# Forget-gate branch projection: the value weights in full-width chunks, with the gate-vector sums and the output banks rescheduled

A Trainium2 kernel in Tile, reviewed for correctness before it was run.

## The reference

~~~python
import math
import jax, jax.numpy as jnp
from jax import lax
import numpy as np
D_MODEL = 1024
BATCH = 1
SEQ = 1024
DEPTH = 1
CHUNK = 64
Q_BLOCK = 128
N_HEADS_A = 8
NOPE_DIM = 64
ROPE_DIM = 32
V_DIM_A = 64
Q_LORA = 384
KV_LORA = 256
N_HEADS_B = 8
HEAD_DIM_B = 64
WIDTH_A = N_HEADS_A * V_DIM_A
WIDTH_B = N_HEADS_B * HEAD_DIM_B
ROPE_THETA = 10000.0
EPS = 1e-6
SPLITS = (Q_LORA, KV_LORA, ROPE_DIM, WIDTH_A, WIDTH_B, WIDTH_B, WIDTH_B,
          N_HEADS_B, WIDTH_B, D_MODEL, D_MODEL)
D_IN = sum(SPLITS)
kernel_name = "hybrid_mla_fox_gated_block"
def rms_norm(x, w):
    xf = x.astype(jnp.float32)
    y = xf * lax.rsqrt(jnp.mean(xf * xf, axis=-1, keepdims=True) + EPS)
    return (y * w.astype(jnp.float32)).astype(x.dtype)
def rope_angles(positions):
    inv_freq = ROPE_THETA ** (-jnp.arange(0, ROPE_DIM, 2, dtype=jnp.float32) / ROPE_DIM)
    ang = positions.astype(jnp.float32)[..., None] * inv_freq
    return jnp.cos(ang), jnp.sin(ang)
def apply_rope(x, cos, sin):
    x1, x2 = jnp.split(x.astype(jnp.float32), 2, axis=-1)
    y = jnp.concatenate([x1 * cos - x2 * sin, x2 * cos + x1 * sin], axis=-1)
    return y.astype(x.dtype)
def chunk_causal_mask(lo, hi):
    qp = lo + jnp.arange(Q_BLOCK)
    kp = jnp.arange(hi)
    return (kp[None, :] // CHUNK) <= (qp[:, None] // CHUNK)
def mla_attention(q_nope, q_rope, k_nope, k_rope, v):
    seq = q_nope.shape[1]
    scale = 1.0 / math.sqrt(NOPE_DIM + ROPE_DIM)
    outs = []
    for i in range(seq // Q_BLOCK):
        lo, hi = i * Q_BLOCK, (i + 1) * Q_BLOCK
        s = (jnp.einsum('bqhd,bkhd->bhqk', q_nope[:, lo:hi], k_nope[:, :hi],
                        preferred_element_type=jnp.float32)
             + jnp.einsum('bqhr,bkr->bhqk', q_rope[:, lo:hi], k_rope[:, :hi],
                          preferred_element_type=jnp.float32)) * scale
        s = jnp.where(chunk_causal_mask(lo, hi), s, -jnp.inf)
        p = jax.nn.softmax(s, axis=-1).astype(v.dtype)
        outs.append(jnp.einsum('bhqk,bkhd->bqhd', p, v[:, :hi]))
    return jnp.concatenate(outs, axis=1)
def fox_attention(q, k, v, log_f):
    seq = q.shape[1]
    scale = 1.0 / math.sqrt(HEAD_DIM_B)
    cum = jnp.swapaxes(jnp.cumsum(log_f, axis=1), 1, 2)
    outs = []
    for i in range(seq // Q_BLOCK):
        lo, hi = i * Q_BLOCK, (i + 1) * Q_BLOCK
        s = jnp.einsum('bqhd,bkhd->bhqk', q[:, lo:hi], k[:, :hi],
                       preferred_element_type=jnp.float32) * scale
        s = s + (cum[:, :, lo:hi, None] - cum[:, :, None, :hi])
        qp = lo + jnp.arange(Q_BLOCK)
        kp = jnp.arange(hi)
        s = jnp.where(kp[None, :] <= qp[:, None], s, -jnp.inf)
        p = jax.nn.softmax(s, axis=-1).astype(v.dtype)
        outs.append(jnp.einsum('bhqk,bkhd->bqhd', p, v[:, :hi]))
    return jnp.concatenate(outs, axis=1)
def setup_inputs(seed: int = 0) -> dict:
    key = jax.random.key(seed)
    ks = jax.random.split(key, 24)
    f32 = jnp.float32
    nrm = lambda k, shape, s: jax.random.normal(k, shape, f32) * s
    gain = lambda k, n: 1.0 + 0.05 * jax.random.normal(k, (DEPTH, n), f32)
    x = jax.random.normal(ks[0], (BATCH, SEQ, D_MODEL), f32)
    c = jax.random.normal(ks[1], (BATCH, D_MODEL), f32)
    offset = jax.random.randint(ks[2], (BATCH, 1), 0, 4096, dtype=jnp.int32)
    positions = offset + jnp.arange(SEQ, dtype=jnp.int32)[None, :]
    return {
        "x": x,
        "c": c,
        "positions": positions,
        "w_ada": nrm(ks[3], (DEPTH, D_MODEL, 3 * D_MODEL), 0.5 * D_MODEL ** -0.5),
        "b_ada": nrm(ks[4], (DEPTH, 3 * D_MODEL), 0.02),
        "norm_w": gain(ks[5], D_MODEL),
        "w_in": nrm(ks[6], (DEPTH, D_MODEL, D_IN), D_MODEL ** -0.5),
        "b_f": jax.random.uniform(ks[7], (DEPTH, N_HEADS_B), f32, 1.0, 5.0),
        "q_lora_norm_w": gain(ks[8], Q_LORA),
        "kv_lora_norm_w": gain(ks[9], KV_LORA),
        "w_uq": nrm(ks[10], (DEPTH, Q_LORA, N_HEADS_A * (NOPE_DIM + ROPE_DIM)), Q_LORA ** -0.5),
        "w_ukv": nrm(ks[11], (DEPTH, KV_LORA, N_HEADS_A * (NOPE_DIM + V_DIM_A)), KV_LORA ** -0.5),
        "qn_nope_a": gain(ks[12], NOPE_DIM),
        "qn_rope_a": gain(ks[13], ROPE_DIM),
        "kn_nope_a": gain(ks[14], NOPE_DIM),
        "kn_rope_a": gain(ks[15], ROPE_DIM),
        "qn_b": gain(ks[16], HEAD_DIM_B),
        "kn_b": gain(ks[17], HEAD_DIM_B),
        "w_branch_a": nrm(ks[18], (DEPTH, WIDTH_A, D_MODEL), WIDTH_A ** -0.5),
        "w_branch_b": nrm(ks[19], (DEPTH, WIDTH_B, D_MODEL), WIDTH_B ** -0.5),
        "w_out": nrm(ks[20], (DEPTH, D_MODEL, D_MODEL), D_MODEL ** -0.5),
    }
def reference(x, c, positions, w_ada, b_ada, norm_w, w_in, b_f, q_lora_norm_w,
              kv_lora_norm_w, w_uq, w_ukv, qn_nope_a, qn_rope_a, kn_nope_a,
              kn_rope_a, qn_b, kn_b, w_branch_a, w_branch_b, w_out):
    B, S, _ = x.shape
    cos, sin = rope_angles(positions)
    split_points = np.cumsum(SPLITS)[:-1].tolist()
    for l in range(DEPTH):
        ada = c @ w_ada[l] + b_ada[l]
        shift, scale, gate = jnp.split(ada, 3, axis=-1)
        h = rms_norm(x, norm_w[l]) * (1.0 + scale[:, None, :]) + shift[:, None, :]
        proj = h @ w_in[l]
        (cq, ckv, k_rope, gate_a, q_b, k_b, v_b, f_b, gate_b,
         mg_a, mg_b) = jnp.split(proj, split_points, axis=-1)
        q = (rms_norm(cq, q_lora_norm_w[l]) @ w_uq[l]).reshape(B, S, N_HEADS_A, NOPE_DIM + ROPE_DIM)
        q_nope, q_rope = q[..., :NOPE_DIM], q[..., NOPE_DIM:]
        kv = (rms_norm(ckv, kv_lora_norm_w[l]) @ w_ukv[l]).reshape(B, S, N_HEADS_A, NOPE_DIM + V_DIM_A)
        k_nope, v_a = kv[..., :NOPE_DIM], kv[..., NOPE_DIM:]
        q_nope = rms_norm(q_nope, qn_nope_a[l])
        q_rope = apply_rope(rms_norm(q_rope, qn_rope_a[l]), cos[:, :, None, :], sin[:, :, None, :])
        k_nope = rms_norm(k_nope, kn_nope_a[l])
        k_rope = apply_rope(rms_norm(k_rope, kn_rope_a[l]), cos, sin)
        o_a = mla_attention(q_nope, q_rope, k_nope, k_rope, v_a).reshape(B, S, WIDTH_A)
        y_a = o_a * jax.nn.silu(gate_a)
        qb = rms_norm(q_b.reshape(B, S, N_HEADS_B, HEAD_DIM_B), qn_b[l])
        kb = rms_norm(k_b.reshape(B, S, N_HEADS_B, HEAD_DIM_B), kn_b[l])
        vb = v_b.reshape(B, S, N_HEADS_B, HEAD_DIM_B)
        log_f = jax.nn.log_sigmoid(f_b.astype(jnp.float32) + b_f[l].astype(jnp.float32))
        o_b = fox_attention(qb, kb, vb, log_f).reshape(B, S, WIDTH_B)
        y_b = o_b * jax.nn.silu(gate_b)
        merged = (jax.nn.sigmoid(mg_a) * (y_a @ w_branch_a[l])
                  + jax.nn.sigmoid(mg_b) * (y_b @ w_branch_b[l]))
        x = x + gate[:, None, :] * (merged @ w_out[l])
    return x
_drawn_inputs = setup_inputs
def setup_inputs(seed=0):
    import zlib
    import numpy as np
    out = dict(_drawn_inputs(seed))
    spreads = {}
    factors = {'b_ada': 5.072,
     'norm_w': 4.421,
     'q_lora_norm_w': 8.0,
     'kv_lora_norm_w': 8.0,
     'w_uq': 3.202,
     'qn_nope_a': 8.0,
     'qn_rope_a': 8.0,
     'kn_nope_a': 8.0,
     'kn_rope_a': 8.0,
     'qn_b': 8.0,
     'kn_b': 8.0}
    for name, (base, spread) in spreads.items():
        noise = np.random.default_rng([zlib.crc32(name.encode()), seed]).standard_normal(out[name].shape)
        drawn = base * np.exp(spread * noise) if base else spread * noise
        out[name] = __import__('jax').numpy.asarray(drawn.astype(out[name].dtype))
    for name, factor in factors.items():
        out[name] = (out[name] * factor).astype(out[name].dtype)
    return out
~~~

## The kernel before

This version passed the check below.

Parts that the change does not touch are left out, as marked.

~~~python
from collections import deque
from contextlib import ExitStack
import numpy as np
import concourse.bass as bass
import concourse.bacc as bacc
import concourse.tile as tile
from concourse import mybir
from concourse.bass_utils import run_bass_kernel_spmd
F32 = mybir.dt.float32
F32R = mybir.dt.float32r
BF16 = mybir.dt.bfloat16
I32 = mybir.dt.int32
AF = mybir.ActivationFunctionType
ALU = mybir.AluOpType
AX = mybir.AxisListType
PSUM = bass.MemoryType.PSUM
P = 128
S = 1024
D = 1024
KT = 8
ST = 8
H = 8
EPS = 1e-6
NEG = -1.0e30
MAGIC = 12582912.0
# ... lines 26 to 34 left out
class Slots:
# ... lines 36 to 44 left out
    def get(self, shape, dtype, name):
# ... lines 46 to 50 left out
        t = self.pools[tag].tile([P, self.width], dtype, tag=tag, name=f"{name}_{tag}_{self.n}")[0:shape[0], 0:n]
# ... lines 52 to 60 left out
class Net:
    STEP = 2490.0
# ... lines 63 to 66 left out
    def rsqrt(self, ssq, n, count, tag, between=iter(())):
        nc, pool = self.nc, self.sp
        v, y, a = (pool.tile([P, 32], F32, tag=f"rs_{q}", name=f"{q}_{tag}", bufs=2)[:, 0:n] for q in "vya")
# ... lines 70 to 78 left out
        return y
    def load_w(self, src, shape, name):
        raw = self.U.get(shape, F32, f"raw_{name}")
        self.nc.sync.dma_start(raw, src)
        return raw
    def split(self, raw, name, scale=None, engine=None):
        nc = self.nc
        engine = engine or nc.vector
# ... lines 87 to 100 left out
        return hi, lo
    def mm(self, out, l, r, start, stop):
        n = int(np.prod(r.shape[1:]))
        self.pe_time += max(4 * n / 2.4, 213.0) if r.dtype == F32 else n / 2.4 + 2
# ... lines 105 to 112 left out
    def bank(self, tag, name):
        pool = self.ps2 if tag in "sng" else self.ps
        return pool.tile([P, 1024 if tag == "s" else 512], F32, tag=tag, bufs=self.bufs[tag], name=name)
    def fill_to(self, t):
        while self.fill is not None and self.pe_time < t and self.pe_time >= self.fill_from:
            r = next(self.fill, None)
            if r is None:
                self.fill = None
            elif r == "wait":
                return
            elif r:
                self.fill_from = self.pe_time + (r if len(self.fbanks) == 1 else 0.0)
    def consts(self):
# ... lines 126 to 129 left out
        self.ident = cp.tile([P, P], F32, name="ident")
        nc.sync.dma_start(self.ident, t["ident"])
        self.vec = cp.tile([P, t["vec"].shape[1]], F32, name="vec")
        nc.sync.dma_start(self.vec, t["vec"])
        self.misc_raw = self.Hs.get([P, 512], F32, "misc")
        self.pos = cp.tile([P, ST], I32, name="pos")
        self.ones = cp.tile([P, 1], F32, name="ones")
        nc.gpsimd.memset(self.ones, 1.0)
        self.eps = cp.tile([P, 1], F32, name="eps")
# ... lines 139 to 152 left out
        self.b1 = cp.tile([P, KT], F32, name="b1")
        nc.vector.tensor_scalar(out=self.b1, in0=self.b_scale, scalar1=1.0, scalar2=None, op0=ALU.add)
        self.vqa = cp.tile([P, 1], F32, name="vqa")
        nc.vector.tensor_scalar(out=self.vqa, in0=self.vqa_raw, scalar1=float(96.0 ** -0.5), scalar2=None, op0=ALU.mult)
        self.vqb = cp.tile([P, 1], F32, name="vqb")
        nc.vector.tensor_scalar(out=self.vqb, in0=self.vqb_raw, scalar1=0.125, scalar2=None, op0=ALU.mult)
        self.maskb = cp.tile([P, P], BF16, name="maskb")
# ... lines 160 to 208 left out
    def phase0(self):
# ... lines 210 to 214 left out
        self.gs = gs = self.sp.tile([P, KT, 2], F32, name="gs")
        acc = self.sp.tile([P, KT, 2], F32, name="ada")
        ssq = self.sp.tile([P, ST], F32, name="xssq")
# ... lines 218 to 223 left out
        def load(kt):
            wada[kt] = [U.get([P, D], F32, f"wada{kt}{e}") for e in range(2)]
            for e in range(2):
                nc.sync.dma_start(wada[kt][e], t["w_ada"][kt][:, e])
        def load_cq(gi, half=None):
            if not half:
                cqw.append(U.get([P, 2, 424], F32, f"raw_cq{gi}"))
# ... lines 231 to 236 left out
        def scale(pair):
            a, b = pair
            v, y, q = (self.sp.tile([P, 32], F32, tag=f"rs_{n}", name=f"{n}_x{a}", bufs=2)[:, 0:2] for n in "vya")
# ... lines 240 to 263 left out
        def evac(st, engines="aa"):
            cols = slice(st * P, (st + 1) * P)
            for j, e in enumerate(engines):
                src = pts[st][j].rearrange("p (k c) -> p k c", k=4)
                (nc.scalar.copy if e == "a" else nc.vector.tensor_copy)(xT[:, 4 * j:4 * j + 4, cols], src)
        def ada_rows(kt, bank):
            b = self.bank(bank, f"pada{kt}")
            for e in range(2):
# ... lines 272 to 307 left out
        self.gcol = self.sp.tile([P, 8], F32, name="gcol")
# ... lines 309 to 319 left out
        root = self.sp.tile([P, 1], F32, name="root")
# ... lines 321 to 433 left out
    def lat_raw(self, lat, st, count=1):
        g, per = st // 4, 2 if lat == "cq" else 4
        if (lat, g) not in self.lssq:
            self.lssq[lat, g] = self.sp.tile([P, 4], F32, tag=f"{lat}ssq", bufs=2, name=f"{lat}ssq{g}")
# ... lines 438 to 463 left out
    def latents(self):
# ... lines 465 to 475 left out
        self.kr = self.sp.tile([P, ST, 32], F32, name="kr_raw")
        self.z = self.sp.tile([P, H, ST], F32, name="z")
# ... lines 478 to 550 left out
    def krope(self):
# ... lines 552 to 555 left out
        ssq = sp.tile([P, ST], F32, name="kr_ssq")
# ... lines 557 to 577 left out
    def forget(self):
# ... lines 579 to 608 left out
        off = self.sp.tile([n, 1], F32, name="fg_off")
# ... lines 610 to 623 left out
    def g2q(self, sp):
        nc, U = self.nc, self.U
        cqh, cql = self.lat["cq"]
        ssq = self.sp.tile([P, 48], F32, tag="qssq", bufs=1, name=f"qssq{sp}")
        s2 = self.sp.tile([P, 32], F32, tag="qss2", bufs=1, name=f"qss2{sp}")
        raws = []
        for e in range(2):
# ... lines 631 to 640 left out
            nc.scalar.activation(q[:, 0:768], raw, AF.Square)
            nc.vector.reduce_sum(ssq[:, 24 * e:24 * e + 24], q[:, 0:768].rearrange("p (h d) -> p h d", d=32), axis=AX.X)
            if e == 0:
                self.fill_to(self.pe_time + 3000)
        s3 = ssq.rearrange("p (e h) -> p e h", e=2)
        t3 = s2.rearrange("p (e h) -> p e h", e=2)
        for e in range(2):
            n3 = s3[:, e, 0:16].rearrange("p (h c) -> p h c", c=2)
            nc.vector.tensor_tensor(out=t3[:, e, 0:8], in0=n3[:, :, 0], in1=n3[:, :, 1], op=ALU.add)
            nc.vector.tensor_scalar(out=t3[:, e, 8:16], in0=s3[:, e, 16:24], scalar1=2.0, scalar2=None, op0=ALU.mult)
        r2 = self.rsqrt(s2, 32, 64, f"g2_{sp}")
        items = []
        for e in range(2):
            st, raw, r = 2 * sp + e, raws[e], r2[:, 16 * e:16 * e + 16]
# ... lines 655 to 657 left out
            nc.vector.tensor_tensor(out=xr, in0=qr,
                                    in1=r[:, 8:16].unsqueeze(2).broadcast_to([P, H, 32]), op=ALU.mult)
            nc.vector.tensor_tensor(out=qn, in0=qn,
                                    in1=r[:, 0:8].unsqueeze(2).broadcast_to([P, H, 64]), op=ALU.mult)
            g = nc.gpsimd
            C = self.tab_q[0][:, st].unsqueeze(1).broadcast_to([P, H, 32])
            Sn = self.tab_q[1][:, st].unsqueeze(1).broadcast_to([P, H, 32])
            g.tensor_tensor(out=t2[:, :, 0:16], in0=xr[:, :, 16:32], in1=Sn[:, :, 0:16], op=ALU.mult)
            g.tensor_tensor(out=t2[:, :, 16:32], in0=xr[:, :, 0:16], in1=Sn[:, :, 16:32], op=ALU.mult)
            g.tensor_tensor(out=xr, in0=xr, in1=C, op=ALU.mult)
            g.tensor_tensor(out=qr, in0=xr, in1=t2, op=ALU.add)
            self.Hs.put(work)
            items.append((self.qa_d[st], raw[:, 0:512], (U, raw)))
        def turned():
            pt = self.bank("t", f"qrt{sp}")
            for g in range(2):
                for e in range(2):
                    self.transpose(pt[:, (2 * g + e) * P:(2 * g + e + 1) * P], raws[e][:, 512 + g * P:512 + (g + 1) * P])
            hl = U.get([P, 2, 512], F32R, f"qrT{sp}")
            hi, lo = hl[:, 0], hl[:, 1]
            nc.scalar.copy(hi, pt)
            nc.vector.tensor_tensor(out=lo, in0=pt, in1=hi.bitcast(F32), op=ALU.subtract)
            return [(self.qr_d[j, :, :, sp * 256:(sp + 1) * 256].rearrange("g p c -> p g c"),
                     x.bitcast(F32).rearrange("p (g c) -> p g c", g=2), (U, hl) if j else None) for j, x in enumerate((hi, lo))]
        self.store(turned, *items)
    def store(self, *items):
        more = []
        for x in self.pending:
            if callable(x):
                more += x()
                continue
            dst, src, slot = x
            self.nc.sync.dma_start(dst, src)
            if slot:
                slot[0].put(slot[1])
        self.pending = (*more, *items)
    def g2k(self, sp):
        nc, U = self.nc, self.U
        ckh, ckl = self.lat["ckv"]
        ssq = self.sp.tile([P, 16], F32, tag="kssq", bufs=1, name=f"kssq{sp}")
        raws, items = [], []
        for e in range(2):
            st = 2 * sp + e
            sl = slice(st * P, (st + 1) * P)
            kv = self.bank("s", f"kv{st}")
            for i in range(2):
                for k in range(2):
                    self.mm3(kv[:, i * 512:(i + 1) * 512], ckh[k][:, sl], ckl[k][:, sl],
                             self.uk[i][0][:, k], self.uk[i][1][:, k], k == 0, k == 1)
            raw = self.Hs.get([P, H, 64], F32, f"kraw{st}")
            raws.append(raw)
            nc.scalar.copy(raw, kv[:, 0:512].rearrange("p (h d) -> p h d", d=64))
            v3 = kv[:, 512:1024].rearrange("p (h d) -> p h d", d=64)
            vhl = U.get([P, H, P], F32R, f"vhl{st}")
            nc.scalar.copy(vhl[:, :, 0:64], v3)
            nc.vector.tensor_tensor(out=vhl[:, :, 64:128], in0=v3, in1=vhl[:, :, 0:64].bitcast(F32), op=ALU.subtract)
            sq = kv[:, 0:512].rearrange("p (h d) -> p h d", d=64)
            nc.scalar.activation(sq, raw, AF.Square)
            nc.vector.reduce_sum(ssq[:, 8 * e:8 * e + 8], sq, axis=AX.X)
            items.append((self.va_d[st], vhl.bitcast(F32), (U, vhl)))
            if e == 0:
                self.fill_to(self.pe_time + 2500)
        r2 = self.rsqrt(ssq, 16, 64, f"g2k_{sp}")
        for e in range(2):
            st, raw, r = 2 * sp + e, raws[e], r2[:, 8 * e:8 * e + 8]
            nc.vector.tensor_tensor(out=raw, in0=raw, in1=r.unsqueeze(2).broadcast_to([P, H, 64]), op=ALU.mult)
            items.append((self.ka_d[st], raw.rearrange("p h d -> p (h d)"), (self.Hs, raw)))
        self.store(*items)
    def g1b(self, hook):
        nc, t, U, Hs = self.nc, self.t, self.U, self.Hs
        w = {}
        def load(ci):
            if ci < 6:
                w[ci] = [self.load_w(t["w_b"][ci, :, 4 * e:4 * e + 4], [P, 4, 256], f"b{ci}_{e}") for e in range(2)]
        load(0)
        yield False
        w[0] = [self.split(x, f"b0_{e}") for e, x in enumerate(w[0])]
        yield False
        for ci in range(6):
            kind, half = ci // 2, ci % 2
            for sp in range(4):
                if sp == 0:
                    load(ci + 1)
                if sp in (1, 2) and ci < 5:
                    w[ci + 1][sp - 1] = self.split(w[ci + 1][sp - 1], f"b{ci + 1}_{sp - 1}")
                if ci == 5 and sp in (0, 2):
                    hook()
                acc = self.fbank(f"b{ci}_{sp}")
                for i in range(2):
                    st = 2 * sp + i
                    sl = slice(st * P, (st + 1) * P)
                    for kt in range(KT):
                        wh, wl = w[ci][kt // 4]
                        for e, (a, b) in enumerate(((self.hT_hi, wh), (self.hT_hi, wl), (self.hT_lo, wh))):
                            self.mm(acc[:, i * 256:(i + 1) * 256], a[:, kt, sl], b[:, kt % 4],
                                    kt == 0 and e == 0, kt == KT - 1 and e == 2)
                            if e == 2 and kt % 2 and (i, kt) != (1, KT - 1):
                                yield False
                a3 = acc.rearrange("p (g d) -> p g d", d=64)
                if kind == 2:
                    vhl = U.get([P, 8, P], F32R, f"bv{ci}_{sp}")
                    nc.scalar.copy(vhl[:, :, 0:64], a3)
                    nc.vector.tensor_tensor(out=vhl[:, :, 64:128], in0=a3, in1=vhl[:, :, 0:64].bitcast(F32), op=ALU.subtract)
                    self.store_b((self.vb_d[2 * sp:2 * sp + 2, :, half * 4:half * 4 + 4].rearrange("s p h d -> p s h d"),
                                  vhl.bitcast(F32).rearrange("p (s h) d -> p s h d", s=2), (U, vhl)))
                else:
                    o = Hs.get([P, 8, 64], F32, f"bo{ci}_{sp}")
                    sq = Hs.get([P, 8, 64], F32, f"bsq{ci}_{sp}")
                    nc.scalar.copy(o, a3)
                    nc.scalar.activation(sq, o, AF.Square)
                    if sp == 0:
                        ssq = self.sp.tile([P, 32], F32, tag="bssq", bufs=2, name=f"bssq{ci}")
                        outs = []
                    nc.vector.reduce_sum(ssq[:, 8 * sp:8 * sp + 8], sq, axis=AX.X)
                    Hs.put(sq)
                    self.store_b()
                    outs.append(o)
                    if sp == 3:
                        r = self.rsqrt(ssq, 32, 64, f"b{ci}_{sp}")
                        dst = (self.qb_d, self.kb_d)[kind]
                        items = []
                        for j, o in enumerate(outs):
                            nc.vector.tensor_tensor(out=o, in0=o, op=ALU.mult,
                                                    in1=r[:, 8 * j:8 * j + 8].unsqueeze(2).broadcast_to([P, 8, 64]))
                            items.append((dst[2 * j:2 * j + 2, :, half * 256:half * 256 + 256].rearrange("s p c -> p s c"),
                                          o.rearrange("p (s h) d -> p s (h d)", s=2), (Hs, o)))
                        self.store_b(*items)
                if sp == 3:
                    for pair in w.pop(ci):
                        U.put(*pair)
                if (ci, sp) == (5, 3):
                    self.store_b()
                    self.g1b_done = True
                yield 1000.0
    def store_b(self, *items):
        for dst, src, slot in self.pending_b:
            self.nc.sync.dma_start(dst, src)
            slot[0].put(slot[1])
        self.pending_b = items
    def gate_load(self, chs):
        for ch in chs:
            self.wg[ch] = self.load_w(self.t["w_gate"][ch], [P, D], f"wg{ch}")
    def gate_sum(self, chs):
        nc = self.nc
        for ch in chs:
            w = self.wg.pop(ch)
            nc.vector.scalar_tensor_tensor(out=w, in0=w, scalar=1.0, in1=self.cb, op0=ALU.mult, op1=ALU.mult,
                                           accum_out=self.gcol[:, ch:ch + 1])
            self.U.put(w)
    def gate_row(self):
        nc = self.nc
        nc.vector.tensor_tensor(out=self.gcol, in0=self.gcol, in1=self.b_gate, op=ALU.add)
        pg = self.bank("t", "pgT")
        self.transpose(pg[0:8, 0:P], self.gcol)
        row = self.Hs.get([8, P], F32, "grow")
        nc.vector.tensor_scalar(out=row, in0=pg[0:8, 0:P], scalar1=0.25, scalar2=None, op0=ALU.mult)
        nc.sync.dma_start(self.gate_d.rearrange("o (c p) -> (o c) p", c=8), row)
        self.Hs.put(row)
    def fbank(self, name):
        self.fturn += 1
        return self.bank(self.fbanks[self.fturn % len(self.fbanks)], name)
    def fillers(self):
        nc, t, U, Hs = self.nc, self.t, self.U, self.Hs
        chunks = [("t", c) for p in range(8) for c in (p, 8 + 2 * p, 9 + 2 * p)]
        chunks += [(0, d) for d in range(4)] + [(1, d) for d in range(4)]
        w, mg = {}, {}
        def load(k):
            if k < len(chunks):
                kind, c = chunks[k]
                src = t["w_t"][c] if kind == "t" else t["w_br"][kind, c]
                w[k] = self.load_w(src, [P, KT, P], f"f{k}")
        def units(k):
            kind, c = chunks[k]
            return [("t", c, 0, sh) for sh in range(2)] if kind == "t" else [
                (kind, 2 * c + e, e, sh) for e in range(2) for sh in range(2)]
        def load_mg(u):
            if u[0] != "t":
                br, dt, _, sh = u
                mg[br, dt, sh] = m = Hs.get([P, 512], F32, f"mg{br}{dt}{sh}")
                nc.sync.dma_start(m, self.mg_d[8 * br + dt][:, sh * 512:(sh + 1) * 512])
        todo = [(k, u) for k in range(len(chunks)) for u in units(k)]
        def first():
            if 0 in w:
                w[0] = self.split(w[0], "f0")
            else:
                load(0)
        low, mA = [], {}
        yield from self.g1b(first)
        for pos, (k, u) in enumerate(todo):
            kind, c, e, sh = u
            start = pos == 0 or todo[pos - 1][0] != k
            last = pos + 1 == len(todo) or todo[pos + 1][0] != k
            if kind == 0 and start and c == 0:
                while not all(isinstance(self.y.get(kk), tuple) for kk in range(4)):
                    yield "wait"
            if start:
                load(k + 1)
            if pos + 1 < len(todo):
                load_mg(todo[pos + 1][1])
            if (last if kind == "t" else (e, sh) == (0, 1)) and k + 1 < len(chunks):
                w[k + 1] = self.split(w[k + 1], f"f{k + 1}")
            wh, wl = w[k]
            sl = slice(sh * 512, (sh + 1) * 512)
            acc = self.fbank(f"f{k}_{sh}{e}")
            if kind == "t":
                ops = [(a[:, kt], b[:, kt, sl]) for kt in range(KT)
                       for a, b in ((wh, self.hT_hi), (wh, self.hT_lo), (wl, self.hT_hi))]
            else:
                ops = [(kk, a, b) for kk in range(4) for a, b in ((wh, 0), (wh, 1), (wl, 0))]
            for i, op in enumerate(ops):
                if kind != "t":
                    kk, a, b = op
                    while not isinstance(self.y.get(4 * kind + kk), tuple):
                        yield "wait"
                    op = a[:, 4 * e + kk], self.y[4 * kind + kk][b][:, sl]
                self.mm(acc, *op, i == 0, i == len(ops) - 1)
                if i < len(ops) - 1:
                    yield False
            if kind == "t":
                th = Hs.get([P, 512], F32, f"th{k}{sh}")
                nc.scalar.activation(th, acc, AF.Tanh, scale=0.5)
                if c < 8:
                    if sh == 0:
                        self.gates[c] = U.get([P, S], F32, f"gate{c}")
                    nc.vector.scalar_tensor_tensor(out=self.gates[c][:, sl], in0=th, scalar=1.0, in1=acc,
                                                   op0=ALU.add, op1=ALU.mult)
                    Hs.put(th)
                else:
                    self.store_b((self.mg_d[c - 8][:, sl], th, (Hs, th)))
            else:
                m = mg.pop((kind, c, sh))
                if kind == 0:
                    if sh == 0:
                        mA[c] = U.get([P, S], F32, f"mA{c}")
                    nc.vector.scalar_tensor_tensor(out=mA[c][:, sl], in0=m, scalar=1.0, in1=acc, op0=ALU.add, op1=ALU.mult)
                else:
                    mf = mA[c][:, sl]
                    nc.vector.scalar_tensor_tensor(out=m, in0=m, scalar=1.0, in1=acc, op0=ALU.add, op1=ALU.mult)
                    nc.vector.tensor_tensor(out=mf, in0=mf, in1=m, op=ALU.add)
                    nc.scalar.copy(self.hT_hi[:, c, sl], mf)
# ... lines 898 to 1024 left out
    def scores(self, n, i):
# ... lines 1026 to 1028 left out
        w = (i + 1) * P
        s = self.bank("n" if i < 4 else "s", f"s{n}_{i}")
        n0 = w if w <= 512 else (w // 2 + 127) // 128 * 128
        base = 0 if w <= 512 else 512 - n0
        segs = [(0, n0), (n0, w)][:1 if w <= 512 else 2]
        ql = slice(i * P, (i + 1) * P)
        for pi, (qq, kk) in enumerate(passes):
            for a, b in segs:
                last = pi == len(passes) - 1
                self.mm(s[:, base + a:base + b], qq[:, ql], kk[:, a:b], pi == 0, last)
        if i == 7:
            self.U.put(*self.qk.pop(n))
        sv = s[:, base:base + w]
        if br == "b":
# ... lines 1043 to 1045 left out
        nm = pa.tile([P, 1], F32, tag="nm", bufs=4, name=f"nm{n}_{i}")
        nc.vector.tensor_reduce(out=nm, in_=sv, axis=AX.X, op=ALU.max, negate=True)
        p = self.Hs.get([P, 512], F32, f"p{n}_{i}") if i < 4 else self.U.get([P, S], F32, f"p{n}_{i}")
        self.p[n, i] = p
        def finish():
            sm = pa.tile([P, 1], F32, tag="sm", bufs=4, name=f"sm{n}_{i}")
            nc.scalar.activation(p[:, 0:w], sv, AF.Exp, bias=nm, accum_out=sm)
            yield
            rs = pa.tile([P, 1], F32, tag="rs", bufs=4, name=f"rs{n}_{i}")
# ... lines 1055 to 1058 left out
    def turn(self, n, g, j):
        nc, pa = self.nc, self.sp
        i0 = max(j - 4 * g, 0)
        c0 = i0 * P
        pt = self.bank("t", f"pt{n}_{g}{j}")
        for i in range(i0, 4):
            self.transpose(pt[:, i * P:(i + 1) * P], self.p[n, 4 * g + i][:, j * P:(j + 1) * P])
        if j >= 4 * g:
            (self.U if g else self.Hs).put(self.p.pop((n, j)))
        pp = self.U.get([P, 2, 512], F32R, f"pp{n}_{g}{j}")
        ph, pl = pp[:, 0], pp[:, 1]
        nc.scalar.copy(ph[:, c0:], pt[:, c0:])
        nc.vector.tensor_tensor(out=pl[:, c0:], in0=pt[:, c0:], in1=ph[:, c0:].bitcast(F32), op=ALU.subtract)
        def product():
            v = self.v[n]
            if j == 0:
                self.o = self.bank("o", f"o{n}_{g}")
            o = self.o
            self.U.put(pp)
            if j < 4 * g + 3:
                self.mm(o[:, c0:], v[:, j], ph[:, c0:], j == 0, False)
                self.mm(o[0:64, c0:], v[:, j, 0:64], pl[:, c0:], False, False)
                return
            self.mm(o[0:64, c0:], v[:, j, 0:64], pl[:, c0:], False, False)
            self.mm(o[:, c0:], v[:, j], ph[:, c0:], False, True)
            if g:
                self.U.put(v)
            tmp = self.Hs.get([P, 512], F32, f"otmp{n}_{g}")
            nc.scalar.copy(tmp[0:64], o[64:128])
            if n % 2 == 0 and g == 0:
                self.opair = self.U.get([P, S], F32, f"op{n}")
            r0 = (n % 2) * 64
            sl = slice(g * 512, (g + 1) * 512)
            op = self.opair[:, sl]
            nc.vector.tensor_tensor(out=op[r0:r0 + 64], in0=o[0:64], in1=tmp[0:64], op=ALU.add)
            self.Hs.put(tmp)
            if n % 2 == 1:
                br, h = self.seq[n]
                gate = self.gates[n // 2]
                if n < 15:
                    nc.gpsimd.tensor_tensor(out=op, in0=op, in1=gate[:, sl], op=ALU.mult)
                    nc.sync.dma_start((self.ya_d if br == "a" else self.yb_d)[h // 2, :, sl], op)
                    if g:
                        self.U.put(self.opair, gate)
                elif g == 0:
                    nc.gpsimd.tensor_tensor(out=op, in0=op, in1=gate[:, sl], op=ALU.mult)
                else:
                    nc.vector.tensor_tensor(out=op, in0=op, in1=gate[:, sl], op=ALU.mult)
                    self.y[7] = hi, lo = self.U.get([P, S], F32R, "yhi7"), self.U.get([P, S], F32R, "ylo7")
                    for e in range(2):
                        sl = slice(512 * e, 512 * e + 512)
                        op = self.opair[:, sl]
                        nc.scalar.copy(hi[:, sl], op)
                        nc.vector.tensor_tensor(out=lo[:, sl], in0=op, in1=hi[:, sl].bitcast(F32), op=ALU.subtract)
                    self.U.put(self.opair, gate)
        return product
    def attention(self):
        N = len(self.seq)
        preps = {n: self.prep_a(n) if n < 8 else self.prep_b(n) for n in range(0, N, 2)}
        parts = {}
        for n in range(2, N, 2):
            for at in ((n - 2, 0), (n - 2, 3), (n - 2, 5), (n - 2, 6), (n - 2, 10), (n - 1, 3)):
                parts[at] = n
        finish, queue = None, []
        next(preps[0])
        self.fill_to(self.pe_time + 10000)
        self.load_v(0)
        self.gate_sum(range(4, 8))
        self.U.put(self.cb)
        for _ in range(5):
            next(preps[0])
            self.fill_to(self.pe_time + 1500)
        for c, i in enumerate((0, 4, 1, 5, 2, 3, 6)):
            if c == 3:
                self.load_v(1)
            if c == 4:
                while not self.g1b_done:
                    next(self.fill)
                self.fbanks = "fg"
            if finish:
                next(finish)
            f = self.scores(0, i)
            if finish:
                next(finish)
            finish = f
            self.fill_to(self.pe_time + 1500)
        due = self.pe_time
        ahead = {1: (0, 7), 2: (1, 0), 4: (1, 1), 6: (1, 2), 8: (1, 3), 7: (1, 4), 9: (1, 5), 11: (1, 6)}
        for n in range(N):
            for k in range(12):
# ... lines 1149 to 1154 left out
                if (n, k) in parts:
                    next(preps[parts[n, k]])
                if k in ahead and n + ahead[k][0] < N:
                    finish = self.scores(n + ahead[k][0], ahead[k][1])
                if last:
                    next(last)
                if k == 2 and 0 < n < N - 1:
                    self.load_v(n + 1)
                for at, call, a in self.extra:
# ... lines 1164 to 1166 left out
                if k not in (1, 5):
                    while queue:
                        queue.pop(0)()
                self.fill_to(due)
                queue.append(pr)
        queue.pop(0)()
    def output(self):
        nc, t, Hs, U = self.nc, self.t, self.Hs, self.U
        gbc = U.get([P, D], F32, "gbc")
        nc.sync.dma_start(gbc, self.gate_d.broadcast_to([P, D]))
        xt = {}
        def load(u):
# ... lines 1179 to 1183 left out
        for u in range(2 * ST):
            c, st = divmod(u, ST)
            if u + 3 < 2 * ST:
                load(u + 3)
            if c == 0 and 2 <= st < 6:
                self.w_out_split(1, st - 2)
            sl = slice(st * P, (st + 1) * P)
            ot = Hs.get([P, 512], F32, f"ot{u}")
            x, n = xt.pop(u), 2 if u == 2 * ST - 1 else 1
            for e in range(n):
                ls = slice(e * 512 // n, (e + 1) * 512 // n)
                cs = slice(c * 512 + ls.start, c * 512 + ls.stop)
                acc = self.bank("ttof"[(u + e) % 4], f"out{u}{e}")[:, ls]
                for k in range(KT):
                    wh, wl = self.wo[c][k // 2]
                    self.mm3(acc, self.hT_hi[:, k, sl], self.hT_lo[:, k, sl], wh[:, k % 2, ls], wl[:, k % 2, ls],
                             k == 0, k == KT - 1)
                nc.vector.tensor_tensor(out=ot[:, ls], in0=acc, in1=gbc[:, cs], op=ALU.mult)
                nc.vector.tensor_tensor(out=ot[:, ls], in0=ot[:, ls], in1=x[:, ls], op=ALU.add)
                nc.sync.dma_start(t["out"][st * P:(st + 1) * P, cs], ot[:, ls])
            Hs.put(ot, x)
    def build(self):
        ctx, tc, t, nc = self.ctx, self.tc, self.t, self.nc
        dp = ctx.enter_context(tc.tile_pool(name="dr", bufs=1, space=bass.MemoryType.DRAM))
        self.qa_d = dp.tile([ST, P, 512], F32, name="qa_d")
        self.ka_d = dp.tile([ST, P, 512], F32, name="ka_d")
        self.qr_d = dp.tile([2, 2, P, S], F32, name="qr_d")
        self.kr_d = dp.tile([2, 32, S], F32, name="kr_d")
        self.va_d = dp.tile([ST, P, H, P], F32, name="va_d")
        self.qb_d = dp.tile([ST, P, 512], F32, name="qb_d")
        self.kb_d = dp.tile([ST, P, 512], F32, name="kb_d")
        self.vb_d = dp.tile([ST, P, H, P], F32, name="vb_d")
        self.bq_d = dp.tile([H, 4, S], F32, name="bq_d")
        self.bk_d = dp.tile([H, 4, S], F32, name="bk_d")
        self.gate_d = dp.tile([1, D], F32, name="gate_d")
        self.ya_d = dp.tile([4, P, S], F32, name="ya_d")
        self.yb_d = dp.tile([4, P, S], F32, name="yb_d")
        self.mg_d = dp.tile([16, P, S], F32, name="mg_d")
        self.ps = ctx.enter_context(tc.tile_pool(name="ps", bufs=1, space=PSUM))
        self.bufs = {"s": 2, "t": 2, "o": 1, "f": 1, "n": 1, "g": 1}
        self.cp = self.sp = ctx.enter_context(tc.tile_pool(name="small", bufs=1))
        hp = ctx.enter_context(tc.tile_pool(name="hp", bufs=1))
        self.hT_hi = hp.tile([P, KT, S], F32R, name="hT_hi")
        self.hT_lo = hp.tile([P, KT, S], F32R, name="hT_lo")
        self.U = Slots(hp, "u", 21, 1024)
        self.Hs = Slots(hp, "h", 11, 512)
        self.fill = None
        self.fbanks, self.fturn, self.g1b_done = "fo", 0, False
        self.pending, self.pending_b = (), ()
        self.seq = [("a", h) for h in range(H)] + [("b", h) for h in range(H)]
        self.passes, self.qk, self.v, self.p, self.gates, self.y, self.wo = {}, {}, {}, {}, {}, {}, {}
        self.extra = []
# ... lines 1236 to 1241 left out
        with tc.manual_schedule():
            with tc.tile_pool(name="ps2a", bufs=1, space=PSUM) as self.ps2:
                self.consts()
                with tc.tile_pool(name="xp", bufs=1) as xp:
                    self.xT = xp.tile([P, KT, S], F32, name="xT")
                    self.phase0()
                self.U.add(ctx.enter_context(tc.tile_pool(name="up", bufs=1)), 8)
# ... lines 1249 to 1258 left out
                for hi, lo in self.uq + list(zip(*self.lat["cq"])):
                    self.U.put(hi, lo)
                uk = [self.load_w(t["w_ukv"][:, :, i * 512:(i + 1) * 512], [P, 2, 512], f"ukv{i}") for i in range(2)]
                self.fill_to(self.pe_time + 5000)
                self.Hs.put(self.tabs[0])
                self.uk = [self.split(w, f"ukv{i}", scale=self.lkv) for i, w in enumerate(uk)]
                self.fill_to(self.pe_time + 6000)
                next(fg, None)
                self.cb = self.U.get([P, D], F32, "cb2")
                nc.sync.dma_start(self.cb, t["c_row"].broadcast_to([P, D]))
                self.gate_load((0, 1))
                for sp in range(4):
                    self.g2k(sp)
                    if sp < 2:
                        self.gate_sum((2 * sp, 2 * sp + 1))
                    if sp < 3:
                        self.gate_load((2 * sp + 2, 2 * sp + 3))
                    self.fill_to(self.pe_time + 6500)
                self.store()
                for hi, lo in self.uk + list(zip(*self.lat["ckv"])):
                    self.U.put(hi, lo)
            self.ps2 = ctx.enter_context(tc.tile_pool(name="ps2b", bufs=1, space=PSUM))
            self.bufs["s"] = 1
            self.attention()
            self.fbanks, self.fill_from = "fgott", 0.0
            for _ in self.fill or ():
                pass
            for kk in range(4, 8):
                self.U.put(*self.y[kk])
            self.w_out_load(1)
            self.output()
def _chunks(w, kt):
    return np.ascontiguousarray(w.reshape(kt, P, w.shape[1]).transpose(1, 0, 2))
def layout(i):
    a = {k: np.asarray(v) for k, v in i.items()}
    f = np.float32
    w_in = a["w_in"][0]
    o = {}
    o["x"] = np.ascontiguousarray(a["x"][0])
# ... lines 1298 to 1319 left out
    inv = np.power(np.float32(10000), -np.arange(0, 32, 2, dtype=f) / np.float32(32)).astype(f)
    misc = np.empty((P, 208), f)
    misc[:, 0:16] = inv
    misc[:, 16:48] = a["qn_rope_a"][0]
    misc[:, 48:80] = a["kn_rope_a"][0]
    misc[:, 80:208] = np.where(np.tril(np.ones((P, P), bool)), f(0), f(NEG))
    o["misc"] = misc
    o["ident"] = np.eye(P, dtype=f)
    r = np.arange(64)
    o["tri"] = ((r[:, None] // 8 == r[None, :] // 8) & (r[:, None] % 8 < r[None, :] % 8)).astype(f)
    o["w_cq"] = _chunks(np.concatenate([w_in[:, 0:384], w_in[:, 640:672], w_in[:, 2720:2728]], 1), 8)
    o["w_ckv"] = _chunks(w_in[:, 384:640], 8)
    o["w_b"] = np.stack([_chunks(w_in[:, 1184 + 256 * c:1184 + 256 * (c + 1)], 8) for c in range(6)])
    t_cols = [672 + 128 * c for c in range(4)] + [2728 + 128 * c for c in range(4)] + [3240 + 128 * c for c in range(16)]
    o["w_t"] = np.stack([_chunks(w_in[:, c:c + 128], 8) for c in t_cols])
    uq = a["w_uq"][0].reshape(384, 8, 96)
    o["w_uq"] = _chunks(np.concatenate([uq[:, :, 0:64].reshape(384, 512), uq[:, :, 64:].reshape(384, 256)], 1), 3)
    ukv = a["w_ukv"][0].reshape(256, 8, 128)
    o["w_ukv"] = _chunks(np.concatenate([ukv[:, :, 0:64].reshape(256, 512), ukv[:, :, 64:].reshape(256, 512)], 1), 2)
    o["w_br"] = np.stack([np.stack([
        np.concatenate([_chunks(a[n][0][:, 128 * d:128 * (d + 1)], 4) for d in (2 * e, 2 * e + 1)], 1)
        for e in range(4)]) for n in ("w_branch_a", "w_branch_b")])
    o["w_out"] = np.stack([np.stack([_chunks(a["w_out"][0][256 * k:256 * (k + 1), 512 * c:512 * (c + 1)], 2)
                                     for k in range(4)]) for c in range(2)])
    return o
def build(nc, arrays):
    t = {k: nc.dram_tensor(f"in_{k}", v.shape, mybir.dt.from_np(v.dtype), kind="ExternalInput").ap()
         for k, v in arrays.items()}
    t["out"] = nc.dram_tensor("out_0_dram", (S, D), F32, kind="ExternalOutput").ap()
    with tile.TileContext(nc) as tc, ExitStack() as ctx:
        Net(ctx, tc, t).build()
def kernel(**inputs):
    arrays = layout(inputs)
    nc = bacc.Bacc("TRN2", target_bir_lowering=False, num_devices=1)
    build(nc, arrays)
    r = run_bass_kernel_spmd(nc, [{f"in_{k}": v for k, v in arrays.items()}], core_ids=[0])
    return np.asarray(r.results[0]["out_0_dram"]).reshape(1, S, D)
~~~

## The change

The value part of the branch-B projection becomes one 512-column pass per sequence tile instead of two 256-column passes. This halves its matmul count and lets each tile's values leave in one contiguous store. The value weights arrive as four two-row-block loads, split under the last key chunk. The four later gate-weight loads move into the attention prologue to make room, the gate bias is added there, and the output projection rotates through five PSUM buffers instead of four.

~~~diff
--- before.py
+++ after.py
@@ -726,23 +726,23 @@
     def g1b(self, hook):
         nc, t, U, Hs = self.nc, self.t, self.U, self.Hs
         w = {}
         def load(ci):
-            if ci < 6:
+            if ci == 4:
+                w[4] = [self.load_w(t["w_bv"][:, 2 * e:2 * e + 2], [P, 2, 512], f"bv_{e}") for e in range(4)]
+            elif ci < 4:
                 w[ci] = [self.load_w(t["w_b"][ci, :, 4 * e:4 * e + 4], [P, 4, 256], f"b{ci}_{e}") for e in range(2)]
         load(0)
         yield False
         w[0] = [self.split(x, f"b0_{e}") for e, x in enumerate(w[0])]
         yield False
-        for ci in range(6):
+        for ci in range(4):
             kind, half = ci // 2, ci % 2
             for sp in range(4):
                 if sp == 0:
                     load(ci + 1)
-                if sp in (1, 2) and ci < 5:
+                if sp in (1, 2) or (ci, sp) == (3, 3):
                     w[ci + 1][sp - 1] = self.split(w[ci + 1][sp - 1], f"b{ci + 1}_{sp - 1}")
-                if ci == 5 and sp in (0, 2):
-                    hook()
                 acc = self.fbank(f"b{ci}_{sp}")
                 for i in range(2):
                     st = 2 * sp + i
                     sl = slice(st * P, (st + 1) * P)
@@ -750,46 +750,62 @@
                         wh, wl = w[ci][kt // 4]
                         for e, (a, b) in enumerate(((self.hT_hi, wh), (self.hT_hi, wl), (self.hT_lo, wh))):
                             self.mm(acc[:, i * 256:(i + 1) * 256], a[:, kt, sl], b[:, kt % 4],
                                     kt == 0 and e == 0, kt == KT - 1 and e == 2)
+                            if (ci, sp, i, kt, e) == (3, 3, 1, 3, 2):
+                                U.put(*w[3][0])
+                                w[4][3] = self.split(w[4][3], "b4_3")
                             if e == 2 and kt % 2 and (i, kt) != (1, KT - 1):
                                 yield False
                 a3 = acc.rearrange("p (g d) -> p g d", d=64)
-                if kind == 2:
-                    vhl = U.get([P, 8, P], F32R, f"bv{ci}_{sp}")
-                    nc.scalar.copy(vhl[:, :, 0:64], a3)
-                    nc.vector.tensor_tensor(out=vhl[:, :, 64:128], in0=a3, in1=vhl[:, :, 0:64].bitcast(F32), op=ALU.subtract)
-                    self.store_b((self.vb_d[2 * sp:2 * sp + 2, :, half * 4:half * 4 + 4].rearrange("s p h d -> p s h d"),
-                                  vhl.bitcast(F32).rearrange("p (s h) d -> p s h d", s=2), (U, vhl)))
-                else:
-                    o = Hs.get([P, 8, 64], F32, f"bo{ci}_{sp}")
-                    sq = Hs.get([P, 8, 64], F32, f"bsq{ci}_{sp}")
-                    nc.scalar.copy(o, a3)
-                    nc.scalar.activation(sq, o, AF.Square)
-                    if sp == 0:
-                        ssq = self.sp.tile([P, 32], F32, tag="bssq", bufs=2, name=f"bssq{ci}")
-                        outs = []
-                    nc.vector.reduce_sum(ssq[:, 8 * sp:8 * sp + 8], sq, axis=AX.X)
-                    Hs.put(sq)
-                    self.store_b()
-                    outs.append(o)
-                    if sp == 3:
-                        r = self.rsqrt(ssq, 32, 64, f"b{ci}_{sp}")
-                        dst = (self.qb_d, self.kb_d)[kind]
-                        items = []
-                        for j, o in enumerate(outs):
-                            nc.vector.tensor_tensor(out=o, in0=o, op=ALU.mult,
-                                                    in1=r[:, 8 * j:8 * j + 8].unsqueeze(2).broadcast_to([P, 8, 64]))
-                            items.append((dst[2 * j:2 * j + 2, :, half * 256:half * 256 + 256].rearrange("s p c -> p s c"),
-                                          o.rearrange("p (s h) d -> p s (h d)", s=2), (Hs, o)))
-                        self.store_b(*items)
+                o = Hs.get([P, 8, 64], F32, f"bo{ci}_{sp}")
+                sq = Hs.get([P, 8, 64], F32, f"bsq{ci}_{sp}")
+                nc.scalar.copy(o, a3)
+                nc.scalar.activation(sq, o, AF.Square)
+                if sp == 0:
+                    ssq = self.sp.tile([P, 32], F32, tag="bssq", bufs=2, name=f"bssq{ci}")
+                    outs = []
+                nc.vector.reduce_sum(ssq[:, 8 * sp:8 * sp + 8], sq, axis=AX.X)
+                Hs.put(sq)
+                self.store_b()
+                outs.append(o)
                 if sp == 3:
-                    for pair in w.pop(ci):
+                    r = self.rsqrt(ssq, 32, 64, f"b{ci}_{sp}")
+                    dst = (self.qb_d, self.kb_d)[kind]
+                    items = []
+                    for j, o in enumerate(outs):
+                        nc.vector.tensor_tensor(out=o, in0=o, op=ALU.mult,
+                                                in1=r[:, 8 * j:8 * j + 8].unsqueeze(2).broadcast_to([P, 8, 64]))
+                        items.append((dst[2 * j:2 * j + 2, :, half * 256:half * 256 + 256].rearrange("s p c -> p s c"),
+                                      o.rearrange("p (s h) d -> p s (h d)", s=2), (Hs, o)))
+                    self.store_b(*items)
+                if sp == 3:
+                    for pair in w.pop(ci)[ci // 3:]:
                         U.put(*pair)
-                if (ci, sp) == (5, 3):
-                    self.store_b()
-                    self.g1b_done = True
                 yield 1000.0
+        w = w[4]
+        for st in range(ST):
+            if st in (1, 5):
+                hook()
+            acc = self.fbank(f"bv_{st}")
+            sl = slice(st * P, (st + 1) * P)
+            for kt in range(KT):
+                wh, wl = w[kt // 2]
+                for e, (a, b) in enumerate(((self.hT_hi, wh), (self.hT_hi, wl), (self.hT_lo, wh))):
+                    self.mm(acc, a[:, kt, sl], b[:, kt % 2], kt == 0 and e == 0, kt == KT - 1 and e == 2)
+                if st == ST - 1 and kt % 2:
+                    U.put(*w[kt // 2])
+                if kt < KT - 1:
+                    yield False
+            a3 = acc.rearrange("p (g d) -> p g d", d=64)
+            vhl = U.get([P, 8, P], F32R, f"bvhl_{st}")
+            nc.scalar.copy(vhl[:, :, 0:64], a3)
+            nc.vector.tensor_tensor(out=vhl[:, :, 64:128], in0=a3, in1=vhl[:, :, 0:64].bitcast(F32), op=ALU.subtract)
+            self.store_b((self.vb_d[st], vhl.bitcast(F32), (U, vhl)))
+            if st == ST - 1:
+                self.store_b()
+                self.g1b_done = True
+            yield 1000.0
     def store_b(self, *items):
         for dst, src, slot in self.pending_b:
             self.nc.sync.dma_start(dst, src)
             slot[0].put(slot[1])
@@ -805,9 +821,8 @@
                                            accum_out=self.gcol[:, ch:ch + 1])
             self.U.put(w)
     def gate_row(self):
         nc = self.nc
-        nc.vector.tensor_tensor(out=self.gcol, in0=self.gcol, in1=self.b_gate, op=ALU.add)
         pg = self.bank("t", "pgT")
         self.transpose(pg[0:8, 0:P], self.gcol)
         row = self.Hs.get([8, P], F32, "grow")
         nc.vector.tensor_scalar(out=row, in0=pg[0:8, 0:P], scalar1=0.25, scalar2=None, op0=ALU.mult)
@@ -1112,9 +1127,9 @@
                         nc.vector.tensor_tensor(out=lo[:, sl], in0=op, in1=hi[:, sl].bitcast(F32), op=ALU.subtract)
                     self.U.put(self.opair, gate)
         return product
     def attention(self):
-        N = len(self.seq)
+        nc, N = self.nc, len(self.seq)
         preps = {n: self.prep_a(n) if n < 8 else self.prep_b(n) for n in range(0, N, 2)}
         parts = {}
         for n in range(2, N, 2):
             for at in ((n - 2, 0), (n - 2, 3), (n - 2, 5), (n - 2, 6), (n - 2, 10), (n - 1, 3)):
@@ -1122,16 +1137,23 @@
         finish, queue = None, []
         next(preps[0])
         self.fill_to(self.pe_time + 10000)
         self.load_v(0)
-        self.gate_sum(range(4, 8))
-        self.U.put(self.cb)
-        for _ in range(5):
+        for i in range(5):
             next(preps[0])
             self.fill_to(self.pe_time + 1500)
+            if i == 2:
+                self.gate_load((4, 5))
+            if i == 4:
+                self.gate_sum((4, 5))
+                self.gate_load((6, 7))
         for c, i in enumerate((0, 4, 1, 5, 2, 3, 6)):
             if c == 3:
                 self.load_v(1)
+            if c == 5:
+                self.gate_sum((6, 7))
+                self.U.put(self.cb)
+                nc.vector.tensor_tensor(out=self.gcol, in0=self.gcol, in1=self.b_gate, op=ALU.add)
             if c == 4:
                 while not self.g1b_done:
                     next(self.fill)
                 self.fbanks = "fg"
@@ -1192,9 +1214,9 @@
             x, n = xt.pop(u), 2 if u == 2 * ST - 1 else 1
             for e in range(n):
                 ls = slice(e * 512 // n, (e + 1) * 512 // n)
                 cs = slice(c * 512 + ls.start, c * 512 + ls.stop)
-                acc = self.bank("ttof"[(u + e) % 4], f"out{u}{e}")[:, ls]
+                acc = self.fbank(f"out{u}{e}")[:, ls]
                 for k in range(KT):
                     wh, wl = self.wo[c][k // 2]
                     self.mm3(acc, self.hT_hi[:, k, sl], self.hT_lo[:, k, sl], wh[:, k % 2, ls], wl[:, k % 2, ls],
                              k == 0, k == KT - 1)
@@ -1270,9 +1292,9 @@
                 for sp in range(4):
                     self.g2k(sp)
                     if sp < 2:
                         self.gate_sum((2 * sp, 2 * sp + 1))
-                    if sp < 3:
+                    if sp < 1:
                         self.gate_load((2 * sp + 2, 2 * sp + 3))
                     self.fill_to(self.pe_time + 6500)
                 self.store()
                 for hi, lo in self.uk + list(zip(*self.lat["ckv"])):
@@ -1328,9 +1350,10 @@
     r = np.arange(64)
     o["tri"] = ((r[:, None] // 8 == r[None, :] // 8) & (r[:, None] % 8 < r[None, :] % 8)).astype(f)
     o["w_cq"] = _chunks(np.concatenate([w_in[:, 0:384], w_in[:, 640:672], w_in[:, 2720:2728]], 1), 8)
     o["w_ckv"] = _chunks(w_in[:, 384:640], 8)
-    o["w_b"] = np.stack([_chunks(w_in[:, 1184 + 256 * c:1184 + 256 * (c + 1)], 8) for c in range(6)])
+    o["w_b"] = np.stack([_chunks(w_in[:, 1184 + 256 * c:1184 + 256 * (c + 1)], 8) for c in range(4)])
+    o["w_bv"] = _chunks(w_in[:, 2208:2720], 8)
     t_cols = [672 + 128 * c for c in range(4)] + [2728 + 128 * c for c in range(4)] + [3240 + 128 * c for c in range(16)]
     o["w_t"] = np.stack([_chunks(w_in[:, c:c + 128], 8) for c in t_cols])
     uq = a["w_uq"][0].reshape(384, 8, 96)
     o["w_uq"] = _chunks(np.concatenate([uq[:, :, 0:64].reshape(384, 512), uq[:, :, 64:].reshape(384, 256)], 1), 3)
~~~

## The check

The check is the build for the chip, then a run in the instruction-level simulator with its race detector on. The run must end, and the outputs must be finite and agree with the reference within bounds. The ways it can end:

A. it passes
B. a data race: two accesses to the same memory (SBUF, PSUM or DRAM) that nothing orders, a PSUM bank conflict among them
C. a semaphore race: a wait that different increments can meet, or an increment or clear that is not ordered with a wait and can change what the wait sees
D. deadlock or hang: instructions wait on each other for ever, whether the build finds the cycle, the simulator stops, or the run times out
E. NaN or inf turns up in an output or on the way
F. wrong values: finite, but they differ from the reference by more than the check allows
G. a read of memory that was never written or still holds another tile's data, or an access out of bounds
H. the build refuses the kernel: no space, an operand or instruction that the hardware rules do not allow, or a check of the builder such as low-precision accumulation
I. the chip stops the program with an error

## The review, before the run

**Weight indexing.** `w_in[:, 2208:2720]` is exactly v_b, because 1184 + 2·512 = 2208. `_chunks(..., 8)` gives [128, 8, 512]. Slice `2 * e:2 * e + 2` is [128, 2, 512], 1024 floats, one U slot. `w[kt // 2]` with `b[:, kt % 2]` addresses row block kt. The four remaining `w_b` chunks cover q and k.

**Loads and splits.** `load(ci + 1)` at ci 0 to 3 loads chunks 1 to 4. For ci = 3, sp = 1, 2, 3 split entries 0, 1, 2. The (3, 3, 1, 3, 2) case splits entry 3. All four are pairs before `w = w[4]`. `load` closes over `w` but is never called after the rebinding.

**Early frees.** `U.put(*w[3][0])` follows the e = 2 matmul of kt = 3 in the last i of the last sp, the final use of that half. `w.pop(ci)[ci // 3:]` then frees only the second half, so there is no double put. In the value loop, `U.put(*w[kt // 2])` runs at odd kt of the last tile, after all three products. Every reuse comes later in program order, so Tile can order the new writes behind the PE reads.

**PSUM.** A value tile is [128, 512] fp32, one full bank, with one start (kt 0, e 0) and one stop (kt 7, e 2). The Trainium skill's PSUM page limits a matmul to one bank of 512 fp32, which this meets exactly. The q/k halves still run one after the other, so the second start cannot damage an open sum.

**Bank "o" handover.** A filler left half done in "o" when attention takes it would deadlock. `while not self.g1b_done: next(self.fill)` still guards the switch to "fg". Each value unit still has eight yields. A step costs 3·(512/2.4+2) = 646 ns against 6·(256/2.4+2) = 652 ns before, so fill progress barely moves.

**Store.** `vhl` [128, 8, 128] into `vb_d[st]` has the same form as the `va_d` store. `store_b` issues each DMA before returning its slot, and the last tile flushes before `g1b_done`.

**Gate sums.** Chunks 0–1 and 2–3 are summed in g2k at sp 0 and 1; the load of 2–3 survives `sp < 1`. Chunks 4–5 load at i = 2 and sum at i = 4. Chunks 6–7 load at i = 4 and sum at c = 5. Only then is `cb` freed and `b_gate` added, once. `gate_row` no longer adds it. Its call is not shown; any call after the prologue reads a finished `gcol`.

**Hook.** It fires twice, at st 1 and 5: first the load, then the split. `fillers` therefore finds `w[0]` as a pair.

**Output banks.** `self.fbanks = "fgott"` is set before `output()`. "g" lives in `ps2b`, which stays open through `ctx`. The `[:, ls]` slice is kept and written before it is read.

**Numerics.** Each output element sums the same products in the same kt and e order. The bias addition only moves.

**Least trusted: U slots.** There are 21 + 8 = 29. During ci = 3, weights hold 4 + 4 raw, rising to 11, or 12 inside a split if it takes two new slots before freeing the raw one. That is about four more than the old peak of 8. The four gate weights that sat in g2k are gone, so that phase roughly balances: 4 uk, 4 latents, 1 cb, 4 value tiles and 12 weights make 25.

In the prologue the count is about 8 value-weight slots, 2 for f0, 2 vhl, 1 cb and 2 gate weights, 15 in all. Adding 8 for an assumed four q/k slots per head, 2 for v and 2 to 3 for p gives 27 or 28. It fits narrowly, and the bodies of `Slots`, `split` and `prep_a` are not shown. An overflow would stop the build. Hs use is unchanged.

Chances: A 84%, B 1%, C 1%, D 4%, E 1%, F 2%, G 1%, H 5%, I 1%.

Forecast: A

## The result

The version passed the check. It also gave the right result on a Trainium2 chip.

## Which parts matter

Each of these was run through the same check:

- the change without its part at lines 730 to 736 (from `if ci < 6:`) of the kernel before: was refused by the build ("IndexError: index 4 for dimension 0 is out of range [0, 4) for [4, 128, 8, 256]. Note bass does not support negative indexing. /   line 118, in fill_to: r = next(self.fill, None) /   line 858, in fillers: yield from self.g1b(first)")
- the change without its part at lines 741 to 754 (from `if sp in (1, 2) and ci < 5:`) of the kernel before: was refused by the build ("ValueError: too many values to unpack (expected 2) /   line 1297, in build: self.fill_to(self.pe_time + 6500) /   line 118, in fill_to: r = next(self.fill, None)")

## Why

The version passed the check and gave the right result on a chip. The two runs with a part left out concern the weight loads and splits of `g1b`.

**The loads must follow the new layout.** `w_b` is now built for `c in range(4)`, so `[4, 128, 8, 256]` has no chunk 4. Trip ci = 3 still calls `load(ci + 1)`. The new branch `if ci == 4:` takes `t["w_bv"][:, 2 * e:2 * e + 2]` instead. With lines 730 to 736 left as before, the build stopped on "index 4 for dimension 0 is out of range [0, 4)". The columns are right as well: `w_in[:, 2208:2720]` starts at 1184 + 4·256 and is 512 wide, the same columns as old chunks 4 and 5.

**Four splits must precede their use in the value loop.** At ci = 3, the trips sp = 1, 2, 3 split entries 0, 1, 2. The line `w[4][3] = self.split(w[4][3], "b4_3")` makes the fourth. With lines 741 to 754 left as before, only entries 0 and 1 become pairs. `wh, wl = w[kt // 2]` then meets an unsplit tile at st = 0, kt = 4. That fits the reported "too many values to unpack (expected 2)". The call chain of that run goes through the `fill_to(self.pe_time + 6500)` of the `g2k` loop, so there the value loop had begun before the `g2k` loop ended.

**The early release comes after the last reader.** `U.put(*w[3][0])` stands after the matmul with sp = 3, i = 1, kt = 3, e = 2. From kt = 4 on, `w[ci][kt // 4]` selects `w[3][1]`. A later tile in the released slot therefore waits on matmuls that precede it in code order, and no cycle forms. `w.pop(ci)[ci // 3:]` returns only the second pair at ci = 3. Releasing one kt sooner would leave a read after the release, and dropping the slice would put the first pair twice (neither was run).

**Slots.** At ci = 3 the weights count 4 split + 4 raw = 8, then 9, 10, 11. The early put lowers this to 9 before the fourth split brings it to 10. Room comes from `if sp < 1`: the four later gate weights no longer load in `g2k`, and they now arrive two at a time in the prologue. The build found space, but the headroom is not shown.

**PSUM.** Each value tile is one start-to-stop group over 512 fp32 columns, exactly the one-bank limit on the Trainium skill's PSUM page. The old value form had two groups per bank, one finished before the other began. In `output`, `fbank` walks "fgott", which is set before the call; "f", "g", "o" and two "t" buffers give five distinct banks.

**Bank "o".** `next(self.fill)` runs until `g1b_done`, and only then does `self.fbanks = "fg"` take "o" away from the fillers. The value part has 8 × 8 = 64 yields, as before (2 × 4 × 8), and 192 matmuls of 512 columns against 384 of 256.

**Stores and gate sum.** `store_b` at st = 0 flushes the four pending key items, and the extra `self.store_b()` at the last tile flushes the last values. The bias add follows `gate_sum((6, 7))` in code and has left `gate_row`, so it happens once. The call of `gate_row` stands in lines left out. No run shown leaves out the gate, store or output parts by themselves.

## On a chip

The result states that the right values also came back from a Trainium2 chip, so little of the correctness question remains open for these inputs. By the Trainium skill's PSUM page, a start flag that spoils another open group gives wrong numbers and no error, so the chip comparison is worth having; by the code, each value tile is the only group open in its bank. Nothing shown says whether the halved matmul count or the fifth output bank makes the kernel faster.

## The review in hindsight

The review forecast A, and that was right. The deciding steps were the count of splits ("sp = 1, 2, 3 split entries 0, 1, 2. The (3, 3, 1, 3, 2) case splits entry 3"), the check that the early put follows the final use of `w[3][0]`, and the matching of `load(ci + 1)` with the new arrays. Both runs with a part left out failed at the loads and splits it had traced.

One comparison is uneven. It sets a new peak of 12, taken inside a split, against an old peak of 8, taken after one: "about four more than the old peak of 8". Counted alike, it is 11 against 8, or 12 against 9, so three more.

The slot total of 27 or 28 out of 29 rests on assumed q/k usage, which the review said. The pass shows that the slots suffice, not how many were spare.

## What to carry to other kernels

When a weight array is regrouped, follow every load and every split to the first trip that consumes it: here, leaving either the old load or the old split schedule in place made the build refuse the kernel. When a buffer is released inside a loop, find its last reader in code order and check that the usual release at the end of the loop skips it. When a matmul output is widened, check it against the 512 fp32 columns of one PSUM bank.
